# A change to a kernel

A Trainium2 kernel in Tile. Each change is traced through the code before it is run; then its result is given, and at the end why.

## The inputs

From the reference program:

~~~python
D_MODEL = 1024
BATCH = 1
SEQ = 256
DEPTH = 1
SSM_HEADS = 16
SSM_HEAD_DIM = 64
SSM_WIDTH = SSM_HEADS * SSM_HEAD_DIM
SSM_GROUPS = 2
SSM_STATE = 128
CONV_WIDTH = 4
CHUNK = 128
CONV_DIM = SSM_WIDTH + 2 * SSM_GROUPS * SSM_STATE
ATT_HEADS = 16
ATT_HEAD_DIM = 64
ATT_WIDTH = ATT_HEADS * ATT_HEAD_DIM
Q_BLOCK = 128
MIX_WIDTH = SSM_WIDTH + ATT_WIDTH
D_FF = 4 * D_MODEL
SPLITS = [SSM_WIDTH,
          SSM_WIDTH + CONV_DIM,
          SSM_WIDTH + CONV_DIM + SSM_HEADS,
          SSM_WIDTH + CONV_DIM + SSM_HEADS + ATT_WIDTH,
          SSM_WIDTH + CONV_DIM + SSM_HEADS + 2 * ATT_WIDTH,
          SSM_WIDTH + CONV_DIM + SSM_HEADS + 3 * ATT_WIDTH]
IN_COLS = SPLITS[-1] + ATT_HEADS
DEEPNORM_ALPHA = (2.0 * DEPTH) ** 0.25
DEEPNORM_BETA = (8.0 * DEPTH) ** -0.25
LN_EPS = 1e-5
RMS_EPS = 1e-5
DEPTH_2 = 2
N_MIXERS = 4
N_MEM = 256
EPS = 1e-6
NEG = -1e30
D_FF_2 = ((8 * D_MODEL // 3 + 255) // 256) * 256
POOL_WINDOWS = (2, 4, 8, 16)
NSA_HEADS = 16
def setup_inputs(seed=0):
    out = dict(first_inputs(seed))
    for name, value in second_inputs(seed + 1).items():
        if name != "x":
            out[name + "_2"] = value
    return out
def setup_inputs(seed=0):
    import zlib
    import numpy as np
    out = dict(_drawn_inputs(seed))
    spreads = {}
    factors = {'b_ada': 3.237,
     'conv_b': 8.0,
     'ssm_norm_w': 3.103,
     'attn_norm_w': 3.121,
     'ln1_b': 5.349,
     'ln2_b': 5.633,
     'ffn1_norm_2': 5.324,
     'mix_norm_2': 3.997,
     'xattn_norm_2': 8.0,
     'mem_norm_2': 8.0,
     'ffn2_norm_2': 6.377,
     'pool_b_2': 3.204,
     'nsa_cmp_pos_2': 2.68,
     'final_norm_2': 2.804}
    for name, (base, spread) in spreads.items():
        noise = np.random.default_rng([zlib.crc32(name.encode()), seed]).standard_normal(out[name].shape)
        drawn = base * np.exp(spread * noise) if base else spread * noise
        out[name] = __import__('jax').numpy.asarray(drawn.astype(out[name].dtype))
    for name, factor in factors.items():
        out[name] = (out[name] * factor).astype(out[name].dtype)
    return out
~~~

## The kernel

This version passes the check below. Parts that the changes do not touch are left out, as marked.

~~~python
from contextlib import ExitStack
import numpy as np
import concourse.bass as bass
import concourse.tile as tile
from concourse import mybir
from concourse._compat import with_exitstack
F32 = mybir.dt.float32
F32R = mybir.dt.float32r
BF16 = mybir.dt.bfloat16
AF = mybir.ActivationFunctionType
OP = mybir.AluOpType
AX = mybir.AxisListType
PSUM = bass.MemoryType.PSUM
S, D, P = 256, 1024, 128
NEG = -1e30
ALPHA = 2.0 ** 0.25
POOL_WINDOWS = (2, 4, 8, 16)
NKF = 22
GROUPS = (12, 10)
VECS = [
    ("c", 8), ("b_ada", 48),
    ("ln1_g", 8), ("ln1_b", 8), ("ssm_norm", 8), ("attn_norm", 8),
# ... lines 23 to 26 left out
VOFF = {}
# ... lines 28 to 31 left out
NVEC = _o
ROWS = ["ln1_g", "ln1_b", "ln2_g", "ln2_b", "pool_b", "pool_scale", "final_norm"]
def feat(v):
    return np.ascontiguousarray(v.reshape(-1, P).T)
def pack_cols(w, width=256):
    k, n = w.shape
    t = w.reshape(k // P, P, n // width, width).transpose(2, 1, 0, 3)
    return np.ascontiguousarray(t).reshape(n // width, P, (k // P) * width)
def pack_rows(w, per=2):
    k, n = w.shape
    t = w.reshape(k // (P * per), per, P, n).transpose(0, 2, 1, 3)
    return np.ascontiguousarray(t).reshape(k // (P * per), P, per * n)
def lay_out(i):
# ... lines 45 to 56 left out
    for l in range(2):
        for n in ("mem_norm", "ffn1_norm", "mix_norm", "xattn_norm", "ffn2_norm"):
            v[f"{n}{l}"] = feat(a[n + "_2"][l])
    o["vecs"] = np.ascontiguousarray(np.concatenate([v[n] for n, _ in VECS], axis=1))
    o["small"] = np.concatenate([a["dt_bias"][0], a["f_bias"][0], a["a_log"][0], a["d_skip"][0]])[None]
    r = {"ln1_g": a["ln1_g"][0], "ln1_b": a["ln1_b"][0], "ln2_g": a["ln2_g"][0],
# ... lines 63 to 80 left out
    o["pw"] = np.ascontiguousarray(pw).reshape(1, P, 2048)
    o["xq"] = np.stack([pack_cols(a["xattn_w_q_2"][l]) for l in range(2)])
    o["xkv"] = np.stack([pack_cols(a["xattn_w_kv_2"][l]) for l in range(2)])
    o["xo"] = np.stack([pack_rows(a["xattn_w_o_2"][l]) for l in range(2)])
# ... lines 85 to 93 left out
    w2 = a["nsa_cmp_w2_2"][0].reshape(2, 2, P, 64).transpose(2, 0, 1, 3)
    o["nw2"] = np.ascontiguousarray(np.concatenate([w2, w2], axis=-1)).reshape(P, 512)
    o["nwo"] = pack_rows(a["nsa_w_o_2"][0][hq])
    m = np.zeros((4, 272, 272), np.float64)
    for g, win in enumerate(POOL_WINDOWS):
        for t in range(272):
            s0 = max(t + 1 - win, 0)
            m[g, s0:t + 1, t] += 1.0 / (t + 1 - s0)
            m[g, t, t] -= 1.0
    pm = np.concatenate([m[:, :128, :128], m[:, 128:256, 128:256], m[:, :128, 128:144]], axis=2)
    o["poolm"] = np.ascontiguousarray(pm.transpose(1, 0, 2).astype(np.float32)).reshape(P, 4 * 272)
    t = np.arange(S)[:, None]
    n = np.arange(16)[None]
    vis = (16 * n + 31 <= t) & (n < 15)
    vm = np.concatenate([np.where(vis, 0.0, NEG), np.repeat(vis.any(1, keepdims=True), 16, 1)], axis=1)
    o["vis"] = np.ascontiguousarray(vm.reshape(2, P, 32).transpose(1, 0, 2).astype(np.float32)).reshape(P, 64)
    hn = np.arange(P)[:, None] // 16
    o["bd"] = np.repeat((hn == np.arange(8)[None]).astype(np.float32), 64, axis=1)
    return o
class Weights:
    def __init__(self, nc, pool, act, nraw, nsplit, ahead):
        self.nc, self.pool, self.act, self.nraw, self.nsplit, self.ahead = nc, pool, act, nraw, nsplit, ahead
        self.extra, self.late = [], None
        self.todo, self.live, self.at, self.n = [], {}, {}, 0
    def add(self, key, ap, split=True):
        n = len(self.todo)
        self.at[key] = n
        e = n % (self.nsplit + len(self.extra)) - self.nsplit
        self.todo.append((key, ap, split, self.extra[e] if e >= 0 else None))
    def emit(self, upto):
        nc = self.nc
        while self.n < min(upto, len(self.todo)):
            key, ap, split, tags = self.todo[self.n]
            self.n += 1
            t = self.pool.tile([P, 2048], F32, tag="raw", name=f"w{self.n}", bufs=self.nraw)
            nc.sync.dma_start(t, ap)
            if callable(split):
                late = self.late
                self.late = lambda: split(t.rearrange("p (k n) -> p k n", k=4))
                if late:
                    late()
                continue
            if split:
                if tags:
                    h, lo = (self.act.tile([P, 2048], F32R, tag=g, name=f"{g}{self.n}", bufs=1) for g in tags)
                else:
                    h, lo = (self.pool.tile([P, 2048], F32R, tag=g, name=f"{g}{self.n}", bufs=self.nsplit) for g in ("hi", "lo"))
                for i in range(4):
                    sl = slice(i * 2048 // 4, (i + 1) * 2048 // 4)
                    nc.scalar.copy(h[:, sl], t[:, sl])
                    nc.vector.tensor_tensor(lo[:, sl], t[:, sl], h[:, sl].bitcast(F32), op=OP.subtract)
                self.live[key] = (h, lo)
            else:
                self.live[key] = (t,)
            if self.late:
                self.late()
                self.late = None
    def get(self, key, k=8):
        self.emit(self.at[key] + 1 + self.ahead)
        r = tuple(y.rearrange("p (k n) -> p k n", k=k) for y in self.live[key])
        return r if len(r) == 2 else r[0]
    def done(self, key):
        del self.live[key]
    def pump(self, splits=True):
        if splits:
            self.emit(self.ahead)
@with_exitstack
def tile_model(ctx: ExitStack, tc: tile.TileContext, I, out, dbg=None):
    nc = tc.nc
    V, A, G, T = nc.vector, nc.scalar, nc.gpsimd, nc.tensor
    cp = ctx.enter_context(tc.tile_pool(name="const", bufs=1))
    wp = ctx.enter_context(tc.tile_pool(name="weights", bufs=1))
    ap_ = ctx.enter_context(tc.tile_pool(name="act", bufs=1))
    pp = ctx.enter_context(tc.tile_pool(name="psum", bufs=1, space=PSUM))
    if dbg is None:
        dbg = lambda *a: None
    counter = [0]
    def nm(s):
        counter[0] += 1
        return f"{s}_{counter[0]}"
    def sb(tag, shape, dt=F32, bufs=1, pool=None):
        return (pool or ap_).tile(shape, dt, tag=tag, name=nm(tag), bufs=bufs)
    def wk(shape=(P, 512), tag="wk"):
        return pp.tile(list(shape), F32, tag=tag, name=nm(tag), bufs=2)
    def ck(shape=(P, 512)):
        return wk(shape, "ck")
    def ring(i, shape):
        return (wk, ck)[i % 2](shape)
    def acc(t, shape=(P, 2, 512)):
        return pp.tile(list(shape), F32, tag=f"acc{t}", name=nm("acc"), bufs=1)
    def mm(o, lhsT, rhs, start=True, stop=True):
        T.matmul(o, lhsT=lhsT, rhs=rhs, start=start, stop=stop)
    def bc(ap, n):
        return ap.unsqueeze(len(ap.shape)).broadcast_to(list(ap.shape) + [n])
    TS = [slice(0, P), slice(P, 2 * P)]
    W = Weights(nc, wp, ap_, 4, 3, 1)
    def add(name, lo, hi, src=None, **kw):
        src = I[name] if src is None else src
        for j in range(lo, hi):
            W.add((name, j), src[j], **kw)
    def add_ffn(n, l):
        k0 = 0
        for k in GROUPS:
            for j in range(k0, k0 + k):
                W.add((f"{n}i{l}", j), I[n + "_i"][l, j])
            for j in range(k0 // 2, (k0 + k) // 2):
                W.add((f"{n}o{l}", j), I[n + "_o"][l, j])
            k0 += k
    def add_x(l):
        for n in ("xq", "xo"):
            for j in range(4):
                W.add((f"{n}{l}", j), I[n][l, j])
    def add_ada(j):
        W.add(("ada", j), I["ada"][j], split=lambda w: ada_step(j, w))
    for j in range(8):
        add("xkv0", j, j + 1, I["xkv"][0])
# ... lines 210 to 219 left out
    W.extra = [("s8_0", "s8_2")]
# ... lines 221 to 224 left out
    W.extra = [("s8_3", "s8_4")]
    add_ffn("ffn1", 0)
    W.extra = []
    add("pw", 0, 1)
    W.extra = []
    add_x(0)
    W.extra = [("s8_0", "s8_1"), ("s8_2", "s8_3")]
    add_ffn("ffn2", 0)
    W.extra = [("s8_3", "s8_4")]
    add_ffn("ffn1", 1)
    W.extra = []
# ... lines 236 to 241 left out
    W.extra = []
    add_x(1)
    W.extra = [("s8_1", "s8_2"), ("s8_3", "s8_4")]
    add_ffn("ffn2", 1)
    mt = [sb(f"x{t}", [P, D]) for t in range(2)]
    for t in range(2):
        nc.sync.dma_start(mt[t], I["mem"][TS[t]])
    vecs = cp.tile([P, NVEC], F32, name="vecs")
    A.dma_start(vecs, I["vecs"])
    small = cp.tile([P, 64], F32, name="small")
    A.dma_start(small, I["small"].broadcast_to([P, 64]))
    def vec(n, j=None):
        o, w = VOFF[n]
        return vecs[:, o:o + w] if j is None else vecs[:, o + j:o + j + 1]
    xT = sb("A1", [P, 8, S])
    W.pump(False)
    wdtf = sb("s8_3", [P, 8, 32])
    A.dma_start(wdtf, I["wdtf"][0].rearrange("p (k n) -> p k n", k=8))
    def const_mask(name, cmp, fill_in, fill_out, pattern, cm, base=0, dt=F32, n=P):
        m = cp.tile([P, n], dt, name=name)
        G.memset(m, fill_in)
        G.affine_select(m, m, pattern=pattern, compare_op=cmp, fill=fill_out, base=base, channel_multiplier=cm)
        return m
# ... lines 265 to 269 left out
    ones = cp.tile([P, P], F32, name="ones")
    G.memset(ones, 1.0)
    mhalf = cp.tile([P, 1], F32, name="mhalf")
    G.memset(mhalf, -0.5)
    junk = cp.tile([P, 512], BF16, name="junk")
    vis = cp.tile([P, 2, 32], F32, name="vis")
    def stat(w=1):
        return sb("stat", [P, w], bufs=24)
    def rstd_from(ss_a, ss_b, eps):
        ms, r = stat(), stat()
        V.tensor_scalar(ms, ss_a, ss_b, D * eps, op0=OP.add, op1=OP.add)
        G.tensor_tensor(r, ms, mhalf, op=OP.pow)
        return r
    last = {}
    def sumsq(src):
        ss = stat(2)
        for h in range(2):
            A.activation(junk, src[:, h * 512:h * 512 + 512], AF.Square, accum_out=ss[:, h:h + 1])
        return ss
    def rms_scale(dst, src, eps):
        ss = sumsq(src)
        r = rstd_from(ss[:, 0:1], ss[:, 1:2], eps)
        for h in range(2):
            sl = slice(h * 512, h * 512 + 512)
            V.tensor_scalar(dst[:, sl], src[:, sl], r, 32.0, op0=OP.mult, op1=OP.mult)
        return dst
    def lazy_hT():
        got = []
        def get():
            if not got:
                got.append(pair_tile(("hTh", "hTl")))
            return got[0]
        return get
    def pair_tile(tags, shape=(P, 8, S)):
        return tuple(sb(g, list(shape), F32R) for g in tags)
    def split_to(dst, src, lo=None):
        last["hi"] = A.copy(dst[0], src)
        i = (lo or V).tensor_tensor(dst[1], src, dst[0].bitcast(F32), op=OP.subtract)
        if lo is not G:
            last["lo"] = i
    def transposes(src, t):
        ps = acc(t, (P, 8, P))
        for f in range(8):
            T.transpose(ps[:, f], src[:, f * P:f * P + P], ident)
        return ps
    def gained(ps, t, dst, gain):
        for q in range(4):
            sl = slice(2 * q, 2 * q + 2)
            tmp = m3([P, 2, P])
            V.tensor_tensor(tmp, ps[:, sl], bc(gain[:, sl], P), op=OP.mult)
            split_to([d[:, sl, TS[t]] for d in dst], tmp, (V,G,V,G)[q])
    def transpose_to(src, t, dst, gain, bias=None):
        ps = transposes(src, t)
        if bias is None:
            return gained(ps, t, dst, gain)
        for q in range(2):
            tmp = m3([P, 4, P])
            for f in range(4):
                k = 4 * q + f
                if q:
                    A.activation(tmp[:, f], ps[:, k], AF.Identity, scale=gain[:, k:k + 1], bias=bias[:, k:k + 1])
                else:
                    V.tensor_scalar(tmp[:, f], ps[:, k], gain[:, k:k + 1], bias[:, k:k + 1], op0=OP.mult, op1=OP.add)
            split_to([d[:, 4 * q:4 * q + 4, TS[t]] for d in dst], tmp)
    def mm3(o, L, R, start=True, stop=True):
        mm(o, L[0], R[0], start=start, stop=False)
        mm(o, L[0], R[1], start=False, stop=False)
        mm(o, L[1], R[0], start=False, stop=stop)
    def pick(pr, *ix):
        return tuple(x[ix] for x in pr)
    ALL = slice(None)
    def out_proj(act, nk, key, cb, tr, k0=0, ks=None, accs=None, last=8, mid=5, hooks=None):
        ks = nk if ks is None else ks
        accs = [acc(0), acc(1)] if accs is None else accs
        def go(k, t):
            w = W.get((key, k // 2), 2)
            a = pick(act(k), ALL, TS[t])
            for h in range(2):
                mm3(accs[t][:, h], a, pick(w, ALL, k % 2, slice(h * 512, h * 512 + 512)), start=k == 0, stop=k == nk - 1)
        end = k0 + ks
        hold = last if end == nk else 0
        for k in range(k0, end - hold):
            go(k, 0)
            go(k, 1)
            if k % 2:
                W.done((key, k // 2))
        if not hold:
            return accs
        for k in range(end - hold, end):
            go(k, 0)
        cb(0, accs[0])
        for n, k in enumerate(range(end - hold, end)):
            go(k, 1)
            if k % 2:
                W.done((key, k // 2))
            if hooks and n in hooks:
                hooks[n]()
            elif n == mid and not hooks:
                tr(0)
        cb(1, accs[1])
    def ft_pair(ps, w, hT, tsl=slice(0, S)):
        for h in range(2):
            for k in range(8):
                wk_ = pick(w, ALL, k, slice(h * P, h * P + P))
                mm3(ps[:, h, tsl], wk_, pick(hT, ALL, k, tsl), start=k == 0, stop=k == 7)
    def in_phase(keys, hT, tr1, evac, evac_tok, first=3, hooks={}):
        pss, pending = [], []
        for i in range(first):
            pss.append(ring(i, (P, 2, 256)))
            tok_proj(W.get(keys[i]), hT(), 0, pss[i][:, 0])
            if i in hooks:
                hooks[i]()
        if first:
            tr1()
        for i, key in enumerate(keys):
            if i < first:
                tok_proj(W.get(key), hT(), 1, pss[i][:, 1])
                W.done(key)
                if pending:
                    pending.pop()()
                pending.append(evac_tok(i, pss[i]))
            else:
                ps = ring(i, (P, 2, S))
                ft_pair(ps, W.get(key), hT())
                if pending:
                    pending.pop()()
                evac(i, ps)
                W.done(key)
        if pending:
            pending.pop()()
    def tok_proj(w, hT, t, ps):
        for k in range(8):
            mm3(ps, pick(hT, ALL, k, TS[t]), pick(w, ALL, k), start=k == 0, stop=k == 7)
    def narrow(w, hT, m):
        pf, pt = ck((P, S)), ck((P, 2, m))
        for k in range(8):
            mm3(pf[0:m], pick(w, ALL, k), pick(hT, ALL, k), start=k == 0, stop=k == 7)
        f = m3([P, S])
        A.copy(f[0:m], pf[0:m])
        for t in range(2):
            T.transpose(pt[:, t], f[0:m, TS[t]], ident[0:m, 0:m])
        return pt
    def m3(shape):
        return sb("m3", shape, bufs=5)
    A0 = lambda shape: sb("A0", shape)
    A1 = lambda shape: sb("A1", shape)
    KV = {}
    dp = ctx.enter_context(tc.tile_pool(name="spill", bufs=1, space=bass.MemoryType.DRAM))
    kvd = [dp.tile([P, 2048], F32, name=f"kvd{i}") for i in range(2)]
# ... lines 419 to 423 left out
    with tc.issue_after(last["hi"].ins), tc.issue_after(last["lo"].ins):
        W.emit(1)
    csil = cp.tile([P, 8], F32, name="csil")
    tc.keep_in_program_order(A.activation(csil, vec("c"), AF.Silu))
    def kv_proj(l, put):
        for j in range(8):
            w = W.get((f"xkv{l}", j))
            ps = wk((P, 2, S))
            if j < 4:
                ft_pair(ps, w, memT[l])
            else:
                for t in range(2):
                    tok_proj(w, memT[l], t, ps[:, t])
            put(j, ps)
            W.done((f"xkv{l}", j))
    def kv_spill(j, ps):
        o_ = m3([P, 2, S])
        A.copy(o_, ps)
        if j == 2:
            tc.keep_in_program_order(A.dma_start(xT, I["xT"].rearrange("p (k t) -> p k t", k=8)))
        if j < 4:
            A.dma_start(kvd[0].rearrange("p (a b) -> p a b", b=S)[:, 2 * j:2 * j + 2], o_)
        else:
            A.dma_start(kvd[1].rearrange("p (t n) -> p t n", t=2)[:, :, (j - 4) * 256:(j - 4) * 256 + 256], o_)
    def kv_tiles():
        return sb("s8_3", [P, 8, S]), sb("s8_4", [P, 2, D])
    def kv_load():
        KT, Vx = kv_tiles()
        G.dma_start(KT.rearrange("p k s -> p (k s)"), kvd[0])
        G.dma_start(Vx.rearrange("p k s -> p (k s)"), kvd[1])
        return KT, Vx
    modc = cp.tile([P, 48], F32, name="modc")
    def ada_step(i, w):
        j, half = divmod(i, 2)
        a = ada_t[:, j % 2]
        E = G if False else V
        for k in range(4):
            c = csil[:, 4 * half + k:4 * half + k + 1]
            if half == k == 0:
                E.tensor_scalar(a, w[:, 0], c, None, op0=OP.mult)
            else:
                E.scalar_tensor_tensor(a, w[:, k], c, a, op0=OP.mult, op1=OP.add)
        if half == 1:
            ps = ck((P, 4))
            for q in range(4):
                mm(ps[:, q:q + 1], a[:, q * P:q * P + P], ones[:, 0:1])
# ... lines 470 to 472 left out
    def mod_row(dst, c0):
        ps = acc(0)
        for k in range(8):
            dg = m3([P, P])
            V.tensor_scalar(dg, ident, modc[:, c0 + k:c0 + k + 1], None, op0=OP.mult)
            mm(ps[:, k // 4, (k % 4) * P:(k % 4) * P + P], ones, dg)
        A.copy(dst, ps.rearrange("p a b -> p (a b)"))
    def drain(g):
        for _ in g:
            pass
    kv_proj(0, kv_spill)
    W.get(("win", 0))
    hT = pair_tile(("hTh", "hTl"))
    for k in range(8):
        V.tensor_scalar(xT[:, k], xT[:, k], modc[:, 8 + k:9 + k], modc[:, k:k + 1], op0=OP.mult, op1=OP.add)
        if k % 2:
            split_to(pick(hT, ALL, slice(k - 1, k + 1)), xT[:, k - 1:k + 1])
    dbg("hT", xT)
    wd2 = [sb("m3", [P, 8, 48], F32R, bufs=5)[:, :, 0:32] for _ in range(2)]
    split_to(wd2, wdtf)
    dps = narrow(wd2, hT, 32)
    sv = sb("sv", [P, 2, 32])
    V.tensor_tensor(sv, dps, small[:, 0:32].unsqueeze(1).broadcast_to([P, 2, 32]), op=OP.add)
# ... lines 496 to 499 left out
    V.tensor_tensor(t1, sv, t1, op=OP.min)
    A.activation(e1, t1, AF.Exp)
    aneg = sb("aneg", [P, 16])
    tc.keep_in_program_order(A.activation(aneg, small[:, 32:48], AF.Exp))
    V.tensor_scalar(t1, e1, 2.0, None, op0=OP.add)
    V.reciprocal(t1, t1)
    V.tensor_tensor(t1, e1, t1, op=OP.mult)
    V.tensor_tensor(t2, t1, t1, op=OP.mult)
# ... lines 508 to 510 left out
    V.scalar_tensor_tensor(pl, pl, 2.0, t1, op0=OP.add, op1=OP.mult)
    V.scalar_tensor_tensor(sp, sv, 0.0, pl, op0=OP.max, op1=OP.add)
    aa = sb("aa", [P, 2, 16])
    V.scalar_tensor_tensor(aa, sp[:, :, 0:16], -1.0, aneg.unsqueeze(1).broadcast_to([P, 2, 16]), op0=OP.mult, op1=OP.mult)
# ... lines 515 to 519 left out
    def conv_chunk(j, ps):
        A.copy(raw[:, j, 3:S + 3], ps)
        A.activation(cv[:, j], ps, AF.Identity, scale=cw[:, j, 3:4], bias=vec("conv_b", j))
        for k in (2, 1, 0):
            V.scalar_tensor_tensor(cv[:, j], raw[:, j, k:k + S], cw[:, j, k:k + 1], cv[:, j], op0=OP.mult, op1=OP.add)
        A.activation(cv[:, j], cv[:, j], AF.Silu)
    def xbc_proj():
        for j in range(6):
            ps = wk((P, 2, S))
            ft_pair(ps, W.get(("win", j)), hT)
            for h in range(2):
                conv_chunk(2 * j + h, ps[:, h])
            W.done(("win", j))
            yield
# ... lines 534 to 537 left out
    def v_proj():
        for j in range(4):
            w = W.get(("win", 6 + j))
            ps = wk((P, 2, 256))
            for t in range(2):
                tok_proj(w, hT, t, ps[:, t])
            for t in range(2):
                A.copy(vaug[:, t, 4 * j:4 * j + 4, 0:64], ps[:, t].rearrange("p (h d) -> p h d", d=64))
            W.done(("win", 6 + j))
            yield
    def qk_proj(half, dst):
        qE, qO, kE, kO = dst
        for i, (e, o_, sc) in enumerate(((qE, qO, 0.125), (kE, kO, 1.0))):
            for q in range(2):
                key = ("win", 10 + 4 * half + 2 * i + q)
                ps = wk((P, 2, S))
                ft_pair(ps, W.get(key), hT)
                A.activation(e[0:64, 2 * q:2 * q + 2], ps[0:64], AF.Copy, scale=sc)
                V.tensor_scalar(o_[64:128, 2 * q:2 * q + 2], ps[64:128], sc, None, op0=OP.mult)
                W.done(key)
                yield
    def z_proj(zs):
        for j in range(4):
            w = W.get(("win", 18 + j))
            ps = wk((P, 2, 256))
            for t in range(2):
                tok_proj(w, hT, t, ps[:, t])
            A.copy(zs[:, :, j * 256:j * 256 + 256], ps)
            W.done(("win", 18 + j))
            yield
# ... lines 568 to 578 left out
    def build_gta(i, c, h0):
        G.tensor_tensor(gta[i], gt.unsqueeze(1).broadcast_to([P, 8, P]), bc(aa[:, c, h0:h0 + 8], P), op=OP.mult)
    build_gta(0, 0, 0)
    build_gta(1, 0, 8)
    def ssd():
        ps = ck((P, 2, 2, P))
        for c in range(2):
            for g in range(2):
                mm(ps[:, c, g], cv[:, g, TS[c]], cv[:, 2 + g, TS[c]])
        V.tensor_tensor(cbm.rearrange("p c g l -> p (c g) l"), ps.rearrange("p c g l -> p (c g) l"),
                        le.unsqueeze(1).broadcast_to([P, 4, P]), op=OP.mult)
        yield
        ps = ck((P, 2, P))
        for g in range(2):
            T.transpose(ps[:, g], cv[:, g, TS[0]], ident)
# ... lines 594 to 645 left out
    def qk_tiles(mk):
        t = mk([P, 4, 4, S])
        qE, qO, kE, kO = (t[:, i] for i in range(4))
        G.memset(t[64:80, 0], 1.0)
        G.memset(qO[0:64], 0.0)
        G.memset(kO[0:64], 0.0)
        return qE, qO, kE, kO
    def selectors(half):
        qE, qO, kE, kO = gts[half]
        G.memset(qO[0:16], 1.0)
        for tile_, p0, off in ((qE, 64, 0), (qO, 0, 1)):
            v = tile_[p0:p0 + 16]
            G.affine_select(v, v, pattern=[[-2, 4], [0, S]], compare_op=OP.is_equal, fill=0.0,
                            base=-8 * half - off, channel_multiplier=1)
        G.tensor_copy(kE[64:80], ncum.unsqueeze(1).broadcast_to([16, 4, S]))
        G.tensor_copy(kO[0:16], ncum.unsqueeze(1).broadcast_to([16, 4, S]))
    drain(ssd())
    gts = [qk_tiles(A0), None]
    ps = ck((P, S))
    mm(ps[0:16, 0:P], sp[:, 0, 16:32], le)
    mm(ps[0:16, P:S], sp[:, 0, 16:32], ones, stop=False)
# ... lines 667 to 674 left out
    def load_rows(tag, *names):
        tl = sb(tag, [P, 2, D])
        for i, n in enumerate(names):
            k = ROWS.index(n)
            G.dma_start(tl[:, i], I["rows"][k:k + 1].broadcast_to([P, D]))
        return [tl[:, i] for i in range(len(names))]
    yat = sb("s8_3", [P, 2, D])
    def fox(half):
        qE, qO, kE, kO = gts[half]
        stash = {}
        def scores(j):
            ps = acc(j % 2)
            s0 = ps[:, 0, 0:256].rearrange("p (h s) -> p h s", h=2)
            s1 = ps[:, 1].rearrange("p (h s) -> p h s", h=2)
            for h, (q, k) in enumerate(((qE[0:80], kE[0:80]), (qO, kO))):
                mm(s0[:, h], q[:, j, 0:P], k[:, j, 0:P], stop=False)
                mm(s0[:, h], identb, negm, start=False)
                mm(s1[:, h], q[:, j, P:S], k[:, j], stop=False)
                mm(s1[:, h, P:S], identb, negm, start=False)
            m0, m1 = stat(2), stat(2)
            V.tensor_reduce(m0, s0, axis=AX.X, op=OP.max, negate=True)
            V.tensor_reduce(m1, s1, axis=AX.X, op=OP.max, negate=True)
            pb = m3([P, 768])
            p0 = pb[:, 0:256].rearrange("p (h s) -> p h s", h=2)
            p1 = pb[:, 256:768].rearrange("p (h s) -> p h s", h=2)
            for h in range(2):
                A.activation(p0[:, h], s0[:, h], AF.Exp, bias=m0[:, h:h + 1])
                A.activation(p1[:, h], s1[:, h], AF.Exp, bias=m1[:, h:h + 1])
            stash[j] = (p0, p1)
        def values(j):
            p0, p1 = stash.pop(j)
            pts = m3([P, 2, 3, P])
            for h in range(2):
                ps = ck((P, 3, P))
                T.transpose(ps[:, 0], p0[:, h], ident)
                T.transpose(ps[:, 1], p1[:, h, 0:P], ident)
                T.transpose(ps[:, 2], p1[:, h, P:S], ident)
                if h == 0:
                    V.tensor_copy(pts[:, h], ps)
                else:
                    A.copy(pts[:, h], ps)
            yield
            po = ck((P, 4, 65))
            for h in range(2):
                hh = 8 * half + 2 * j + h
                mm(po[:, h], pts[:, h, 0], vaug[:, 0, hh])
                mm(po[:, 2 + h], pts[:, h, 1], vaug[:, 0, hh], stop=False)
                mm(po[:, 2 + h], pts[:, h, 2], vaug[:, 1, hh], start=False)
            rv = stat(4)
            V.reciprocal(rv, po[:, :, 64])
            c0 = (8 * half + 2 * j) * 64
            for t in range(2):
                V.tensor_tensor(yat[:, t, c0:c0 + P].rearrange("p (h d) -> p h d", d=64), po[:, 2 * t:2 * t + 2, 0:64],
                                bc(rv[:, 2 * t:2 * t + 2], 64), op=OP.mult)
        for j in range(4):
            scores(j)
            yield
            if j:
                yield from values(j - 1)
                yield
        yield from values(3)
    drain(fox(0))
    drain(qk_proj(1, gts[1]))
# ... lines 738 to 756 left out
    for t in range(2):
        G.dma_start(xs[t], I["x"][TS[t]])
    gn1 = cp.tile([P, 16], F32, name="gn1")
    V.tensor_tensor(gn1[:, 0:8], vec("ln1_g"), modc[:, 32:40], op=OP.mult)
# ... lines 761 to 770 left out
    def layer_norm_hat(t, a, row, x):
# ... lines 772 to 777 left out
        for h in range(2):
            V.bn_stats(st[:, h], r[:, h * 512:h * 512 + 512])
        mv = stat(2)
        V.bn_aggr(mv, st.rearrange("p a b -> p (a b)"))
        ve, rs = stat(), stat()
        V.tensor_scalar(ve, mv[:, 1:2], 1e-5, None, op0=OP.add)
        G.tensor_tensor(rs, ve, mhalf, op=OP.pow)
# ... lines 785 to 789 left out
    def cb_ln1(t, a):
        r = layer_norm_hat(t, a, g1p, xs[t])
        state[t] = r
        G.tensor_tensor(xs[t], r, ln1g, op=OP.mult)
        G.tensor_tensor(xs[t], xs[t], ln1b, op=OP.add)
    def tr_ln1(t):
        transpose_to(state[t], t, hT2(), gn1[:, 0:8], gn1[:, 8:16])
    out_proj(lambda k: pick(yTa if k < 8 else yTs, ALL, k % 8), 16, "wout", cb_ln1, tr_ln1)
    def hidden():
        t = pair_tile(("A0", "A1"), (P, 16, S))
        return lambda k: pick(t, ALL, k)
    def ffw(keys_in, key_out, hT, tr_in, evac_of, per, nk, groups, next_cb, next_tr, first=3, between=None, **kw):
        accs, k0 = None, 0
        for n, g in enumerate(groups):
            hid = hidden()
            in_phase(keys_in[k0 // per:(k0 + g) // per], hT, tr_in, *evac_of(hid), first if n == 0 else 0)
            if n and between:
                between()
            accs = out_proj(lambda k: hid(k - k0), nk, key_out, next_cb, next_tr, k0, g, accs, **kw)
            k0 += g
    def back(tok):
        n = tok.shape[2] // P
        ps = ck((P, n, S))
        for h in range(n):
            for t in range(2):
                T.transpose(ps[:, h, TS[t]], tok[:, t, h * P:h * P + P], ident)
        return ps
    def ev_relu2(hid):
        def ev(i, ps):
            tmp = m3([P, 2, S])
            A.activation(tmp, ps, AF.Relu)
            V.tensor_tensor(tmp, tmp, tmp, op=OP.mult)
            for h in range(2):
                split_to(hid(2 * i + h), tmp[:, h], G)
        def ev_tok(i, ps):
            tmp = m3([P, 2, 256])
            A.activation(tmp, ps, AF.Relu)
            V.tensor_tensor(tmp, tmp, tmp, op=OP.mult)
            def later():
                pt = back(tmp)
                for h in range(2):
                    split_to(hid(2 * i + h), pt[:, h])
            return later
        return ev, ev_tok
    dbg("x1", xs[0])
    dbg("X1", xs[1])
    ln2g, ln2b = load_rows("s8_1", "ln2_g", "ln2_b")
    mod_row(g2p, 40)
    def rms_cb(t, x_new):
        state[t] = rms_scale(sb("xn", [P, D]), x_new, 1e-6)
    def cb_ln2(t, a):
        r = layer_norm_hat(t, a, g2p, xs[t])
        xn = xs[t]
        for h in range(2):
            sl = slice(h * 512, h * 512 + 512)
            V.tensor_tensor(xn[:, sl], r[:, sl], ln2g[:, sl], op=OP.mult)
            V.tensor_tensor(xn[:, sl], xn[:, sl], ln2b[:, sl], op=OP.add)
        rms_cb(t, xn)
    def tr_rms(norm, dst):
        def tr(t):
            transpose_to(state[t], t, dst(), vec(norm))
        return tr
    hTn = lazy_hT()
    tr_a = tr_rms("ffn1_norm0", hTn)
    ffw([("ffi", j) for j in range(16)], "ffo", hT2, lambda: tr_ln1(1), ev_relu2, 2, 32, (16, 16), cb_ln2, tr_a)
    dbg("x2", xs[0])
    dbg("X2", xs[1])
    def residual_cb(scale):
        def cb(t, a):
            xn = xs[t]
            for h in range(2):
                sl = slice(h * 512, h * 512 + 512)
                V.scalar_tensor_tensor(xn[:, sl], a[:, h], scale, xn[:, sl], op0=OP.mult, op1=OP.add)
            rms_cb(t, xn)
        return cb
    def ev_glu(hid):
        def ev(i, ps):
            g = m3([P, 2, S])
            A.activation(g[:, 0], ps[:, 0], AF.Silu)
            V.tensor_tensor(g[:, 1], g[:, 0], ps[:, 1], op=OP.mult)
            split_to(hid(i), g[:, 1], G)
        def ev_tok(i, ps):
            g = m3([P, 2, 2, P])
            A.activation(g[:, 0], ps[:, :, 0:P], AF.Silu)
            V.tensor_tensor(g[:, 1], g[:, 0], ps[:, :, P:2 * P], op=OP.mult)
            def later():
                split_to(hid(i), back(g[:, 1])[:, 0])
            return later
        return ev, ev_tok
    def ffn(n, l, hT, tr_in, next_cb, next_tr, **kw):
        ffw([(f"{n}i{l}", j) for j in range(NKF)], f"{n}o{l}", hT, lambda: tr_in(1), ev_glu, 1, NKF, GROUPS,
            next_cb, next_tr, **kw)
    def xattn(l, hT, tr_in, next_cb, next_tr, hooks={}):
        qx = A0([P, 8, S])
        ot = sb("A1", [P, 2, 8, S], F32R)
        oT = (ot[:, 0], ot[:, 1])
        px = sb("s8_2", [P, 4, 2, S])
        def ev(i, ps):
            A.activation(qx[:, 2 * i:2 * i + 2], ps, AF.Copy, scale=1.0 / 16)
            if i >= 1:
                scores(i - 1)
            if i >= 3:
                values(i - 3)
        def ev_tok(i, ps):
            tmp = m3([P, 2, 256])
            A.activation(tmp, ps, AF.Copy, scale=1.0 / 16)
            def later():
                A.copy(qx[:, 2 * i:2 * i + 2], back(tmp))
                if i >= 1:
                    scores(i - 1)
            return later
        def scores(h):
            KT = KV[l][0]
            for t in range(2):
                ps = ck((P, S))
                for f in range(2):
                    mm(ps, qx[:, 2 * h + f, TS[t]], KT[:, 2 * h + f], start=f == 0, stop=f == 1)
                m, sm, rv = stat(), stat(), stat()
                V.tensor_reduce(m, ps, axis=AX.X, op=OP.max, negate=True)
                pr = px[:, h, t]
                A.activation(pr, ps, AF.Exp, bias=m, accum_out=sm)
                V.reciprocal(rv, sm)
                V.tensor_scalar(pr, pr, rv, None, op0=OP.mult)
        def values(h):
            Vx = KV[l][1]
            ps = ck((P, 2, S))
            for n in range(2):
                for t in range(2):
                    T.transpose(ps[:, n, TS[t]], px[:, h, t, n * P:n * P + P], ident)
            pT = m3([P, 2, S])
            V.tensor_copy(pT, ps)
            po = ck((P, 2, S))
            for f in range(2):
                for n in range(2):
                    mm(po[:, f], Vx[:, n, h * 256 + f * P:h * 256 + f * P + P], pT[:, n], start=n == 0, stop=n == 1)
            split_to(pick(oT, ALL, slice(2 * h, 2 * h + 2)), po)
        in_phase([(f"xq{l}", j) for j in range(4)], hT, lambda: tr_in(1), ev, ev_tok, 3, hooks)
        scores(3)
        for h in range(1, 4):
            values(h)
        out_proj(lambda k: pick(oT, ALL, k), 8, f"xo{l}", next_cb, next_tr, last=6, mid=4)
    state_pool = {}
    pm = sb("s8_2", [P, 4, 272])
    G.dma_start(pm, I["poolm"].rearrange("p (g n) -> p g n", g=4))
    prow, srow = load_rows("s8_1", "pool_b", "pool_scale")
    hnt = sb("s8_0", [P, 2, D])
    G.tensor_tensor(prow, prow, srow, op=OP.mult)
    def cb_pool_in(t, a):
        xn = xs[t]
        for h in range(2):
            sl = slice(h * 512, h * 512 + 512)
            V.scalar_tensor_tensor(xn[:, sl], a[:, h], 0.5, xn[:, sl], op0=OP.mult, op1=OP.add)
        ss = sumsq(xn)
        rs = rstd_from(ss[:, 0:1], ss[:, 1:2], 1e-6)
        hn = hnt[:, t]
        for h in range(2):
            sl = slice(h * 512, h * 512 + 512)
            V.tensor_scalar(hn[:, sl], xn[:, sl], rs, 32.0, op0=OP.mult, op1=OP.mult)
        state_pool[t] = hn
        G.tensor_tensor(xn, xn, prow, op=OP.add)
    ng = vec("mix_norm0")
    pool_t = []
    def pool_p(t):
        if not pool_t:
            pool_t.append(pair_tile(("s8_3", "s8_4")))
        pT = pool_t[0]
        for q in range(2):
            ps = ck((P, 4, P))
            for f in range(4):
                ff = 4 * q + f
                g = ff // 2
                fs = slice(ff * P, ff * P + P)
                mm(ps[:, f], state_pool[t][:, fs], pm[:, g, t * P:t * P + P], stop=t == 0)
                if t == 1:
                    mm(ps[:, f, 0:16], state_pool[0][:, fs], pm[:, g, 256:272], start=False)
            for f in range(4):
                ff = 4 * q + f
                hi = pT[0][:, ff, TS[t]]
                A.activation(hi, ps[:, f], AF.Copy, scale=ng[:, ff:ff + 1])
                V.scalar_tensor_tensor(pT[1][:, ff, TS[t]], ps[:, f], ng[:, ff:ff + 1], hi.bitcast(F32),
                                       op0=OP.mult, op1=OP.subtract)
    def pool_y(t):
        pT, wpool = pool_t[0], W.get(("pw", 0))
        a = acc(t)
        for g in range(4):
            for k in range(2):
                mm3(a[:, g // 2, (g % 2) * 256:(g % 2) * 256 + 256], pick(pT, ALL, 2 * g + k, TS[t]),
                    pick(wpool, ALL, 2 * g + k), start=k == 0, stop=k == 1)
        xn = xs[t]
# ... lines 979 to 985 left out
    tr = tr_rms("xattn_norm0", hTx)
    ffn("ffn1", 0, hTn, tr_a, cb_pool_in, None, hooks={2: lambda: pool_p(0), 5: lambda: pool_y(0)})
    tr(0)
    def pool_y1():
        pool_y(1)
        W.done(("pw", 0))
        KV[0] = kv_load()
    pool_hooks = {0: lambda: pool_p(1), 1: pool_y1}
    dbg("x4", xs[0])
    dbg("X4", xs[1])
# ... lines 996 to 1007 left out
    def mem_prep():
        mem1 = sb("s8_2", [P, 2, D])
        memT[1] = pair_tile(("s8_0", "s8_1"))
        for t in range(2):
            G.dma_start(mem1[:, t], I["mem"][TS[t]])
            rms_scale(mem1[:, t], mem1[:, t], 1e-6)
            for q in range(2):
                ps = ck((P, 4, P))
                for f in range(4):
                    T.transpose(ps[:, f], mem1[:, t, (4 * q + f) * P:(4 * q + f) * P + P], ident)
                tmp = m3([P, 4, P])
                sl = slice(4 * q, 4 * q + 4)
                V.tensor_tensor(tmp, ps, bc(vec("mem_norm1")[:, sl], P), op=OP.mult)
                split_to([d[:, sl, TS[t]] for d in memT[1]], tmp, G)
    ffn("ffn1", 1, hTm, tr3, residual_cb(0.5), tr4, between=mem_prep)
    dbg("x7", xs[0])
    dbg("X7", xs[1])
    hT = hTn()
    a0, a1 = A0([P, 4096]), A1([P, 4096])
    qn = a0[:, 0:2048].rearrange("p (k s) -> p k s", k=8)
# ... lines 1028 to 1051 left out
    for t in range(2):
        if t:
            tr4(1)
        for b in range(2):
            tok_proj(W.get(("nin", 4 + b)), hT, t, pss[b][:, t])
    for b in range(2):
        A.copy(va[:, :, b, :, 0:64], pss[b].rearrange("p t (g d) -> p t g d", d=64))
        W.done(("nin", 4 + b))
    pg = narrow(ng2, hT, 48)
    A.activation(gates, pg, AF.Exp, scale=-1.0)
    V.tensor_scalar(gates, gates, 1.0, None, op0=OP.add)
    V.reciprocal(gates, gates)
    for b in range(2):
        ps = wk((P, 2, S))
        ft_pair(ps, W.get(("nin", b)), hT)
        for g in range(4):
            src = ps[(g % 2) * 64:(g % 2) * 64 + 64, g // 2]
            for par in range(2):
                pd = bass.AP(src.tensor, src.offset + par * src.ap[-1][0],
                             [list(src.ap[0]), [2 * src.ap[-1][0], 16], [16 * src.ap[-1][0], 15]])
                (V.tensor_copy if par == 0 else A.copy)(kvs[par * 64:par * 64 + 64, b, :, g * 15:g * 15 + 15], pd)
        W.done(("nin", b))
    for b in range(2):
        ps = ck((P, 2, 61))
        for h in range(2):
            for k in range(16):
                w1 = W.get(("nw1", 2 * b + k // 8))
                mm(ps[:, h], w1[:, k % 8, h * P:h * P + P], kvs[:, b, k], start=k == 0, stop=k == 15)
        for i in range(2):
# ... lines 1081 to 1085 left out
        V.tensor_tensor(u2, u, u, op=OP.mult)
        V.tensor_scalar(u2, u2, 0.044715, 1.0, op0=OP.mult, op1=OP.add)
        V.tensor_tensor(u2, u2, u, op=OP.mult)
        A.activation(u2, u2, AF.Tanh, scale=float(np.sqrt(2.0 / np.pi)))
        V.tensor_scalar(u2, u2, 0.5, 0.5, op0=OP.mult, op1=OP.add)
        for h in range(2):
            V.tensor_tensor(hg[:, b, h, :, 0:15], u2[:, h, 0:60].rearrange("p (g n) -> p g n", n=15),
                            u[:, h, 0:60].rearrange("p (g n) -> p g n", n=15), op=OP.mult)
    ps = ck((P, 4, 16))
    for h in range(2):
        mm(ps.rearrange("p g n -> p (g n)"), nw2[:, 0, h], hg[:, 0, h].rearrange("p g n -> p (g n)"),
# ... lines 1097 to 1100 left out
    for o_ in range(2):
        ps = ck((P, 64))
        for h in range(2):
            ex = sb("hgx", [P, 4, 2, 16], bufs=1)
            V.tensor_copy(ex, hg[:, 1, h, 2 * o_:2 * o_ + 2].unsqueeze(1).broadcast_to([P, 4, 2, 16]))
            mm(ps, ex.rearrange("p a b c -> p (a b c)"), nw2[:, 1, h, 0:64], start=h == 0, stop=h == 1)
        V.tensor_tensor(bd[o_], bdm, ps.unsqueeze(1).broadcast_to([P, 8, 64]), op=OP.mult)
    for b in range(2):
        ps = wk((P, 2, S))
        ft_pair(ps, W.get(("nin", 2 + b)), hT)
        A.copy(kk[:, :, b], ps)
        W.done(("nin", 2 + b))
    def nq_proj(j):
        for q in range(2):
            key = ("nin", 6 + 2 * j + q)
            ps = wk((P, 2, S))
            ft_pair(ps, W.get(key), hT)
            A.activation(qn[:, 4 * j + 2 * q:4 * j + 2 * q + 2], ps, AF.Copy, scale=0.125)
            W.done(key)
            yield
    def compressed(o_):
        for t in range(2):
            ps = ck((P, 8, 16))
            for c in range(4):
                mm(ps[:, 2 * c:2 * c + 2], qn[:, 4 * o_ + c, TS[t]], kc[:, 2 * o_:2 * o_ + 2])
            pc = m3([P, 8, 16])
            V.tensor_tensor(pc, ps, vis[:, t, 0:16].unsqueeze(1).broadcast_to([P, 8, 16]), op=OP.add)
            m, sm = stat(8), stat(8)
            V.tensor_reduce(m, pc, axis=AX.X, op=OP.max)
            V.tensor_tensor(pc, pc, bc(m, 16), op=OP.subtract)
            A.activation(pc, pc, AF.Exp)
            V.tensor_reduce(sm, pc, axis=AX.X, op=OP.add)
            V.reciprocal(sm, sm)
            V.scalar_tensor_tensor(sm, sm, vis[:, t, 16:17], gates[:, t, 8 * o_:8 * o_ + 8], op0=OP.mult, op1=OP.mult)
            V.tensor_tensor(pc, pc, bc(sm, 16), op=OP.mult)
            ps = ck((P, P))
            T.transpose(ps, pc.rearrange("p h n -> p (h n)"), ident)
            pcT = m3([P, P])
            V.tensor_copy(pcT, ps)
            po = ck()
            mm(po, pcT, bd[o_].rearrange("p h d -> p (h d)"))
            A.copy(on[:, t, o_ * 512:o_ * 512 + 512], po)
            yield
    def branches(o_):
        stash = {}
        heads = [(4 * o_ + r, e) for r in range(4) for e in range(2)]
        def scores(i):
            c, e = heads[i]
            b0 = slice(64 * e, 64 * e + 64)
            ps = acc(i % 2)
            s0 = ps[:, 0, 0:256].rearrange("p (b s) -> p b s", b=2)
            s1 = ps[:, 1].rearrange("p (b s) -> p b s", b=2)
            nm2 = negm.unsqueeze(1).broadcast_to([P, 2, P])
            mm(s0, qn[b0, c, TS[0]], kk[b0, c // 4, :, 0:P], stop=False)
            mm(s0, identb, nm2, start=False)
            mm(s1, qn[b0, c, TS[1]], kk[b0, c // 4], stop=False)
            mm(s1[:, :, P:S], identb, nm2, start=False)
            m0, m1 = stat(2), stat(2)
            V.tensor_reduce(m0, s0, axis=AX.X, op=OP.max, negate=True)
            V.tensor_reduce(m1, s1, axis=AX.X, op=OP.max, negate=True)
            pb = m3([P, 768])
            p0 = pb[:, 0:256].rearrange("p (h s) -> p h s", h=2)
            p1 = pb[:, 256:768].rearrange("p (h s) -> p h s", h=2)
            for b in range(2):
                A.activation(p0[:, b], s0[:, b], AF.Exp, bias=m0[:, b:b + 1])
                A.activation(p1[:, b], s1[:, b], AF.Exp, bias=m1[:, b:b + 1])
            stash[i] = (p0, p1)
        def values(i):
            c, e = heads[i]
            g = 2 * o_ + e
            hh = 2 * c + e
            p0, p1 = stash.pop(i)
            pts = m3([P, 2, 3, P])
            for b in range(2):
                ps = ck((P, 3, P))
                T.transpose(ps[:, 0], p0[:, b], ident)
                T.transpose(ps[:, 1], p1[:, b, 0:P], ident)
                T.transpose(ps[:, 2], p1[:, b, P:S], ident)
                A.copy(pts[:, b], ps)
            yield
            po = ck((P, 2, 2, 65))
            for b in range(2):
                mm(po[:, 0, b], pts[:, b, 0], va[:, 0, b, g])
                mm(po[:, 1, b], pts[:, b, 1], va[:, 0, b, g], stop=False)
                mm(po[:, 1, b], pts[:, b, 2], va[:, 1, b, g], start=False)
            rv = sb("rv", [P, 2, 2], bufs=4)
            V.reciprocal(rv, po[:, :, :, 64])
            V.tensor_tensor(rv, rv, gates[:, :, 16:48].rearrange("p t (b h) -> p t b h", b=2)[:, :, :, hh], op=OP.mult)
            ob = m3([P, 2, 2, 64])
            V.tensor_tensor(ob.rearrange("p t b d -> p (t b) d"), po[:, :, :, 0:64].rearrange("p t b d -> p (t b) d"),
                            bc(rv.rearrange("p t b -> p (t b)"), 64), op=OP.mult)
            dst = on[:, :, c * P + e * 64:c * P + e * 64 + 64]
            G.tensor_tensor(dst, dst, ob[:, :, 0], op=OP.add)
            G.tensor_tensor(dst, dst, ob[:, :, 1], op=OP.add)
# ... lines 1195 to 1206 left out
    def kv_keep(j, ps):
        if j < 4:
            A.copy(KV[1][0][:, 2 * j:2 * j + 2], ps)
        else:
            A.copy(KV[1][1][:, :, (j - 4) * 256:(j - 4) * 256 + 256], ps)
# ... lines 1212 to 1216 left out
        ps = transposes(on[:, t], t)
# ... lines 1218 to 1231 left out
    def cb_final(t, a):
        r = xs[t]
        for h in range(2):
            sl = slice(h * 512, h * 512 + 512)
            V.scalar_tensor_tensor(r[:, sl], a[:, h], 0.5, r[:, sl], op0=OP.mult, op1=OP.add)
        ss = sumsq(r)
        rs = rstd_from(ss[:, 0:1], ss[:, 1:2], 1e-6)
        V.scalar_tensor_tensor(r, r, rs, frow, op0=OP.mult, op1=OP.mult)
        nc.sync.dma_start(out[TS[t]], r)
    ffn("ffn2", 1, hTn, tr2, cb_final, lambda t: None)
def kernel(**inputs):
# ... lines 1243 to 1247 left out
    aps = {k: nc.dram_tensor(f"in_{k}", v.shape, mybir.dt.from_np(v.dtype), kind="ExternalInput").ap()
           for k, v in laid.items()}
    out = nc.dram_tensor("out_y", (S, D), F32, kind="ExternalOutput").ap()
# ... lines 1251 to 1255 left out
~~~

## The check

Each version is built for the chip and then run in the instruction-level simulator with its race detector on. The run must end, and the outputs must be finite and agree with the reference within bounds. A version can fail by a data race, a semaphore race, a deadlock, NaN or inf, wrong values, a read of memory that it has not written, or a refusal by the build. The simulator fills memory that was never written with NaN and refuses most reads of bytes that still belong to an earlier tile. Tile gives a tile its slot at its first write; tiles of one tag take their slots in the order in which the code first writes them, while other ready work may be reordered; a deadlock over slots is found when the kernel is built.

## Change 1, to the kernel above

~~~diff
--- before.py
+++ after.py
@@ -148,8 +148,8 @@
             if self.late:
                 self.late()
                 self.late = None
-    def get(self, key, k=8):
-        self.emit(self.at[key] + 1 + self.ahead)
+    def get(self, key, k=8, ahead=None):
+        self.emit(self.at[key] + 1 + (self.ahead if ahead is None else ahead))
         r = tuple(y.rearrange("p (k n) -> p k n", k=k) for y in self.live[key])
         return r if len(r) == 2 else r[0]
     def done(self, key):
@@ -342,7 +342,7 @@
         ks = nk if ks is None else ks
         accs = [acc(0), acc(1)] if accs is None else accs
         def go(k, t):
-            w = W.get((key, k // 2), 2)
+            w = W.get((key, k // 2), 2, 0 if k // 2 == nk // 2 - 1 else None)
             a = pick(act(k), ALL, TS[t])
             for h in range(2):
                 mm3(accs[t][:, h], a, pick(w, ALL, k % 2, slice(h * 512, h * 512 + 512)), start=k == 0, stop=k == nk - 1)
@@ -923,7 +923,7 @@
                 for n in range(2):
                     mm(po[:, f], Vx[:, n, h * 256 + f * P:h * 256 + f * P + P], pT[:, n], start=n == 0, stop=n == 1)
             split_to(pick(oT, ALL, slice(2 * h, 2 * h + 2)), po)
-        in_phase([(f"xq{l}", j) for j in range(4)], hT, lambda: tr_in(1), ev, ev_tok, 3, hooks)
+        in_phase([(f"xq{l}", j) for j in range(4)], hT, lambda: tr_in(1), ev, ev_tok, 4, hooks)
         scores(3)
         for h in range(1, 4):
             values(h)
~~~

### Trace

1. Hunks in order.
- `get` gains `ahead`; emission runs to `at[key] + 1 + ahead`. It touches tags raw (4 slots), hi/lo (3 slots) and the extra tags.
- `go` passes 0 on the last weight block of every `out_proj`, so the next phase's first block is emitted later.
- `xattn` calls `in_phase` with `first=4` instead of 3. All four xq blocks take the token path. It touches PSUM tags wk and ck (2 slots each), hi/lo, `ev`, `ev_tok`, `values`, `oT`.

2. Hunks 1 and 2. For xo, `nk=8`, so k=6 and 7 give `k // 2 == 3` and `emit(at+1)`; the block itself is still emitted. k=4 and 5 emit one ahead, which is block 3. The next block is emitted by its own `get`. Where `late` ada steps were still pending, their timing could move; those lines are left out. In the printed code every block is written before its first read.

3. hi/lo slots with `first=4`. `add_x` runs with `W.extra = []`, so `e = n % 3 - 3 < 0` and every xq and xo block uses hi/lo with `bufs=3`. First loop of `in_phase`, layer 0:
- i=0: `get(xq0,0)` emits xq0 and xq1.
- i=1: emits xq2.
- i=2: emits xq3, because `in_phase` still uses ahead 1.
- i=3: emits xo0.
The readers of xq0 include `tok_proj(W.get(key), hT(), 1, pss[0][:, 1])` in the second loop. Under `first=3`, xq3 took xq0's slot after that read, and nothing ahead of that read consumed xq3.

4. Does `first=4` close a cycle here? `tok_proj(xq3, t=0)` is now written before `tr1()`. It reads xq3's hi/lo, which need xq0's slot, which frees after xq0's t=1 matmuls. Those need `hT` tile 1 from `tr1()`, which is `transposes` into `acc(1)` and then `gained`. None of these reads xq3. Ready work may be reordered, so the t=1 matmuls can be scheduled ahead of the xq3 matmuls. The xq0 to xq3 tiles are first written in code order, and xq0's release does not need xq3. This chain alone forms no cycle.

5. PSUM ring. `pss[0]` is wk, `pss[1]` ck, `pss[2]` wk, `pss[3]` ck; each is (128, 2, 256) fp32, 2048 bytes, one bank. With `first=4`, both ck slots are held by `pss[1]` and `pss[3]`; before, one ck slot stayed free. `pss[1]` is released after `A.activation(tmp, ps, AF.Copy, scale=1.0 / 16)` at second-loop i=1, which follows its t=1 matmuls.

6. Layer 0 hooks: `pool_hooks = {0: lambda: pool_p(1), 1: pool_y1}`; the call that passes them is left out, but the keys match `hooks[i]()` in the first loop. ck first writes in code order: two tiles in `pool_p(1)` (after i=0), `pss[1]`, `pss[3]`, then `back(tmp)` of i=0, which runs at i=1 via `pending.pop()()`. The pool tiles are read inside `pool_p` and released early. `pss[3]` takes a pool tile's slot, so it has a slot available, but its first write needs xq3.

7. Follow the ck order to the end.
- `back0` is written after `pss[3]`'s first write and needs `pss[1]`'s slot. `pss[1]` frees after xq1's t=1 matmuls and one copy, and neither needs xq3.
- `scores(0)` (inside `later` of i=1) and `back1` then rotate through that one slot while `pss[3]` holds the other, if slots come from a free pool.
- `pss[3]`'s t=1 matmuls need only xq3 and `hT`, so they can complete and release it. Its evacuation needs an m3 tile that comes after `tmp0` to `tmp2` in write order; m3 has 5 slots, and `later` holds only those tmps.
- If `back1` needs `pss[3]`'s slot, `tmp3` needs `tmp2` written (from `pss[2]`, which is free to go), with four m3 tiles live at most.
No cycle over ck appears. xo0, emitted at i=3, waits for xq1's slot, and its copies block no first write that xq1's release needs.

8. Which calls disappear? `ev` runs only for `i >= first`. With four keys and `first=4`, it never runs. `ev` held `if i >= 3: values(i - 3)`, the only call of `values(0)`. `ev_tok.later` calls only `scores(i - 1)`: i=1, 2, 3 give scores 0, 1, 2, and `scores(3)` follows. The tail is `for h in range(1, 4): values(h)`.

9. `values(h)` writes `split_to(pick(oT, ALL, slice(2 * h, 2 * h + 2)), po)`, so chunks 2 to 7 of `ot` are written and chunks 0 and 1 are not. `out_proj(lambda k: pick(oT, ALL, k), 8, ...)` with `last=6` runs `go(0, 0)` first, reading `oT[:, 0, 0:128]` as `lhsT`. `ot` has tag A1, whose slot earlier held the FFN's `hidden()` tile. Those bytes still belong to that earlier tile.

10. Weighing. A build-time slot deadlock from four live xq blocks on three slots would come first, but steps 4 to 7 found no cycle once reordering is allowed; a queue-order cycle stays possible. The missing `values(0)` is certain on every schedule. The first matmul of xo0's `out_proj` is expected to be refused as a read of another tile's bytes.

Verdict before the run: it reads memory that it has not written, or goes out of bounds (chance of passing: 2 in 100).

### Result

The version read memory that it had not written, or went out of bounds.

~~~text
RuntimeError: Attempt to read data for sbuf tensor A1_430_7342 (id: 624) accessed memory that's potentially conflicting with
  - A1_384_6368 (line 175, id: 544)
~~~

## Trying a fix

Steps 8 and 9 found it: `A1_430_7342` (id 624) is likely `ot`, read by `out_proj` in chunks 0 and 1, and `A1_384_6368` (line 175, id 544) is the earlier A1 tile there. The tail has to supply `values(0)`, which `first=4` dropped.

~~~diff
--- before.py
+++ after.py
@@ -926,5 +926,5 @@
         in_phase([(f"xq{l}", j) for j in range(4)], hT, lambda: tr_in(1), ev, ev_tok, 4, hooks)
         scores(3)
-        for h in range(1, 4):
+        for h in range(4):
             values(h)
         out_proj(lambda k: pick(oT, ALL, k), 8, f"xo{l}", next_cb, next_tr, last=6, mid=4)
~~~

The tail now fills chunks 0 to 7 of `ot` before `out_proj`, in both layers. `scores(0)` has written `px[:, 0]` by then, and `values(0)` adds two ck tiles and one m3 tile, each read soon after its write. The unpatched build already reached the simulator with four token blocks, so a slot deadlock is unlikely. What remains is a second fault hidden behind the first read, such as one in the later layer. Chance of passing: 91 in 100.

The patched version passed the check.

The run confirms that the lost call was the fault and that four token-path blocks build and run; the patched version was not run on a chip. The patch cures the fault and keeps all three hunks, though no run tested the emission hunks alone. In program order all four `values(h)` now follow `scores(3)`; before the change `values(0)` came ahead of it. `ev` is left as dead code in `xattn`, with its `values(i - 3)`; an edit inside `ev` would not help, since `first=4` never calls it.

## Why change 1 failed

The deciding rule, that the simulator refuses most reads of bytes that still belong to an earlier tile, comes from the check and the message; that chunks 0 and 1 lacked a writer comes from the code. Before the change, `first=3` sent i=3 through `ev`, whose `values(i - 3)` wrote them.

A chip would be harmed: stale bytes would replace head 0's output in the xo projection. The calls of `xattn` are on left-out lines, so that this holds in both layers is inferred from `add_x(0)` and `add_x(1)`.

The trace in hindsight. Steps 8 and 9 decided it.

Step 3 is false in "i=0: `get(xq0,0)` emits xq0 and xq1". In layer 0, `W.get(("pw", 0))` in `pool_y(0)`, with ahead 1, has already emitted xq0, so i=0 emits only xq1. Step 1 is false in "the last weight block of every `out_proj`": the test is `k // 2 == nk // 2 - 1`, so the first-group `out_proj` calls in `ffw` never pass 0.

The results settle the slot-cycle doubt of steps 4 to 7 and 10: the failing kernel built and ran as far as the refused read, and the patched version, which also holds four token-path blocks, ran to its end.

Step 2 (ada steps) and step 6 (the call passing `pool_hooks`) rested on left-out lines. Step 7 guessed at free-pool slot rotation.

To carry over. When a change moves the threshold that splits loop trips between two callbacks, list every call that the losing callback made on those trips, with its index, and see that another path still makes it where its result is needed. Then check that each slice of the output tile still has a writer before its first read.
